# A change to a kernel

A Trainium2 kernel in Tile for eight cores. Each change is traced through the code before it is run; then its result is given, and at the end why.

## The inputs

From the reference program:

~~~python
D_MODEL = 1024
BATCH = 1
SEQ = 512
DEPTH = 2
GRID_W = 64
CTX_LEN = 256
N_MIXERS = 2
N_HEADS = 16
N_KV_HEADS = 4
HEAD_DIM = 64
GROUP = N_HEADS // N_KV_HEADS
Q_WIDTH = N_HEADS * HEAD_DIM
KV_WIDTH = N_KV_HEADS * HEAD_DIM
WINDOW = 128
BLOCK = 128
SPAN = BLOCK + 2 * WINDOW
ROPE_BASE = 10000.0
AXIS_DIM = HEAD_DIM // 2
FOURIER_GROUPS = 4
FOURIER_GROUP_CH = D_MODEL // FOURIER_GROUPS
D_FF = 2816
N_MOD = 9
LN_EPS = 1e-5
ALPHA = (2.0 * DEPTH) ** 0.25
BETA = (8.0 * DEPTH) ** -0.25
NEG_INF = -1e30
N_ATTN_LAYERS = (DEPTH + N_MIXERS - 1) // N_MIXERS
N_FOURIER_LAYERS = (DEPTH + N_MIXERS - 2) // N_MIXERS
kernel_name = "hybrid_window_sink_gqa_fnet_macaron_deepnorm"
_drawn_inputs = setup_float32
def setup_float32(seed: int = 0) -> dict:
    key = jax.random.key(0)
    ks = jax.random.split(key, 16)
    def nrm(k, shape, s):
        return jax.random.normal(k, shape, jnp.float32) * s
    qkv_w = Q_WIDTH + 2 * KV_WIDTH
    return {
        "x": nrm(ks[0], (BATCH, SEQ, D_MODEL), 1.0),
        "c": nrm(ks[1], (BATCH, D_MODEL), 1.0),
        "ctx": nrm(ks[2], (BATCH, CTX_LEN, D_MODEL), 1.0),
        "c_ctx": nrm(ks[3], (D_MODEL,), 1.0),
        "mod_w": nrm(ks[4], (DEPTH, D_MODEL, N_MOD * D_MODEL), D_MODEL ** -0.5),
        "mod_b": nrm(ks[5], (DEPTH, N_MOD * D_MODEL), 0.02),
        "ln_g": 1.0 + nrm(ks[6], (DEPTH, 3, D_MODEL), 0.02),
        "ln_b": nrm(ks[7], (DEPTH, 3, D_MODEL), 0.02),
        "ffn_wi": nrm(ks[8], (DEPTH, 2, D_MODEL, 2 * D_FF), D_MODEL ** -0.5),
        "ffn_wo": nrm(ks[9], (DEPTH, 2, D_FF, D_MODEL), BETA * D_FF ** -0.5),
        "attn_wqkv": nrm(ks[10], (N_ATTN_LAYERS, D_MODEL, qkv_w), D_MODEL ** -0.5),
        "attn_bqkv": nrm(ks[11], (N_ATTN_LAYERS, qkv_w), 0.02),
        "attn_wo": nrm(ks[12], (N_ATTN_LAYERS, Q_WIDTH, D_MODEL), BETA * Q_WIDTH ** -0.5),
        "attn_sink": nrm(ks[13], (N_ATTN_LAYERS, N_HEADS), 1.0),
        "fourier_wo": nrm(ks[14], (N_FOURIER_LAYERS, D_MODEL, D_MODEL), BETA * D_MODEL ** -0.5),
    }
def setup_float32(seed=0):
    import zlib
    import numpy as np
    out = dict(_drawn_inputs(seed))
    spreads = {}
    factors = {'mod_b': 4.112, 'attn_bqkv': 8.0, 'attn_sink': 8.0}
    for name, (base, spread) in spreads.items():
        noise = np.random.default_rng([zlib.crc32(name.encode()), seed]).standard_normal(out[name].shape)
        drawn = base * np.exp(spread * noise) if base else spread * noise
        out[name] = __import__('jax').numpy.asarray(drawn.astype(out[name].dtype))
    for name, factor in factors.items():
        out[name] = (out[name] * factor).astype(out[name].dtype)
    return out
def setup_inputs():
    return {k: jnp.asarray(v).astype(jnp.bfloat16) for k, v in setup_float32(0).items()}
~~~

## The kernel

This version passes the check below. Parts that the changes do not touch are left out, as marked.

~~~python
import math
import ml_dtypes
import numpy as np
import concourse.bass as bass
import concourse.tile as tile
from concourse import mybir
BF = mybir.dt.bfloat16
F32 = mybir.dt.float32
I32 = mybir.dt.int32
ACT = mybir.ActivationFunctionType
ALU = mybir.AluOpType
AX = mybir.AxisListType
# ... lines 13 to 15 left out
ALPHA = 4.0 ** 0.25
EPS = 1e-5
NEG = -1e30
FJ = [(0, 128), (128, 128), (256, 96)]
# ... lines 20 to 28 left out
def _tables():
    bf = ml_dtypes.bfloat16
    ident = np.eye(128, dtype=np.float32)
    row, col = np.arange(128)[:, None], np.arange(128)[None, :]
# ... lines 33 to 44 left out
    small = np.concatenate([ident, upper, lower] + sels, axis=1).astype(bf)
# ... lines 46 to 63 left out
    return small, rope, csg, csl
def kernel(tc, ins, outs):
    nc = tc.nc
    out = outs[0]
    small_np, rope_np, csg_np, csl_np = _tables()
    small_d = nc.inline_tensor(small_np, name="tab_small")
# ... lines 70 to 76 stand in the diff
        for _ in range(n):
            if not pending:
                return
            for d in pending.pop(0)():
                tc.add_manual_dep(
                    d.ins, inst.ins.name,
                    mybir.DependencyInfo(mybir.DependencyClass.Sync, mybir.DependencyReason.DATA),
                    reason="spread the loads",
                )
    with (
        tc.sbuf_pool(name="const", bufs=1) as cp,
        tc.sbuf_pool(name="wts", bufs=2) as wp,
        tc.sbuf_pool(name="work", bufs=2) as wk,
# ... lines 90 to 111 stand in the diff
        ):
            sems = list(col.sems)
            def exchange(dst, src, **kw):
                sem = sems.pop(0)
# ... lines 116 to 124 stand in the diff
            m_lo = small[:, 256:384]
# ... lines 126 to 134 stand in the diff
                so = ins["ffn_wo"][l, i]
                def wi(t, off, c0, c1):
                    if k not in wi_t:
                        wi_t[k] = (wp.tile([128, 8, 352], BF, name="wa"), wp.tile([128, 8, 352], BF, name="wg"))
                    return [nc.sync.dma_start(out=wi_t[k][t][:, c0:c1, :],
                                              in_=si[:, c0:c1, bass.ds(pid * 352 + off, 352)])]
                def wo(j0, j1):
                    if k not in wo_t:
                        wo_t[k] = wp.tile([128, 3, 1024], BF, name="wo")
                    w = wo_t[k]
                    if j0 == 2:
# ... lines 146 to 152 stand in the diff
                return [nc.sync.dma_start(out=modw[:, c0:c1], in_=ins["mod_w"][l, :, c0:c1])]
            wqkv = cp.tile([128, 8, 256], BF, name="wqkv")
            wsrc = ins["attn_wqkv"][0].rearrange("(c p) f -> p c f", p=128)
            bqkv = cp.tile([128, 2], BF, name="bqkv")
            sink_b = cp.tile([128, 2], BF, name="sink_b")
            rope = cp.tile([128, 512], BF, name="rope")
            awo = cp.tile([128, 1024], BF, name="awo")
            csg = cp.tile([128, 2, 256], BF, name="csg")
            fwo = cp.tile([128, 1024], BF, name="fwo")
            ab = ins["attn_bqkv"][0]
            csl_box = []
            def load_csl(i):
                if not csl_box:
                    csl_box.append(cp.tile([128, 2, 4, 512], BF, name="csl", tag="x_raw"))
# ... lines 167 to 192 left out
            nc.scalar.activation(sc[:], cc[:], ACT.Silu)
            vecs = cp.tile([128, 3, 96], F32, name="vecs")
            def vec_T(i, rows):
                ps = misc_bank([128, 128], BF)
                nc.tensor.transpose(ps[:, 0:rows], vec_raw[0:rows, i, :], ident[0:rows, 0:rows])
                nc.vector.tensor_copy(vecs[:, i, 0:rows], ps[:, 0:rows])
            modv = [cp.tile([128, 72, 2], F32, name="modv0"), cp.tile([128, 72, 1], F32, name="modv1")]
            def mods_send(l, k0, k1, rx, nv):
                nk = k1 - k0
                ps = misc_bank([128, nk * nv])
                for k in range(nk):
# ... lines 204 to 211 stand in the diff
                red = wk.tile([128, nk * nv], F32, name="mod_red")
                nc.vector.tensor_reduce(red[:], rx[:].rearrange("p r f -> p f r"), axis=AX.X, op=ALU.add)
                nc.vector.tensor_tensor(dst, red[:].rearrange("p (k v) -> p k v", v=nv),
                                        vecs[:, l, k0:k1].unsqueeze(2).to_broadcast([128, nk, nv]), op=ALU.add)
# ... lines 216 to 222 stand in the diff
                for b in (b0, b0 + 1):
                    ps = mm_bank([128, 8, 128], BF)
                    for c in range(8):
                        nc.tensor.transpose(ps[:, c, :], x_raw[:, b, c * 128:(c + 1) * 128], ident)
                    if b % 2:
                        nc.vector.tensor_copy(xT[:, :, b, :], ps[:])
                    else:
                        nc.scalar.copy(xT[:, :, b, :], ps[:])
                for b in (b0, b0 + 1):
                    nc.vector.tensor_scalar(XA[:, :, b, :], xT[:, :, b, bass.ds(pidv * 16, 16)], ALPHA, None, op0=ALU.mult)
            def mod_x(b0, v, eng):
                for c, e in enumerate(eng):
                    o = xT[:, c, b0:b0 + 2, :]
                    if e == "A":
                        nc.scalar.activation(o, o, ACT.Identity, bias=modv[0][:, c, v:v + 1], scale=sc1[:, c, v:v + 1])
# ... lines 238 to 353 stand in the diff
            def lnrow(kind, l, i):
# ... lines 355 to 369 stand in the diff
                return t[:]
# ... lines 371 to 393 stand in the diff
            for k, l, i in ((1, 0, 1), (2, 1, 0)):
                for ls in load_ffn(k, l, i):
                    pending += ls
                if k == 2:
                    pending += [load_fourier, lambda: load_csl(0), lambda: load_csl(1)]
            for ls in load_ffn(3, 1, 1):
                pending += ls
# ... lines 401 to 428 stand in the diff
            qT = cp.tile([65, 4, 2, 128], BF, name="qT")
            kT = cp.tile([65, 6, 128], BF, name="kT")
# ... lines 431 to 438 stand in the diff
            oT = cp.tile([128, 4, 128], BF, name="oT")
            def qkv(b0, nb):
                n, T = nb * 16, nb * 128
                rhs = ag_rhs(b0)
                evs = {}
                for which in ((1, 0) if b0 < 4 else (1,)):
                    ps = mm_bank([128, T])
                    for c in range(8):
                        nc.tensor.matmul(ps[:], wqkv[:, c, which * 128:(which + 1) * 128], rhs(c), start=c == 0, stop=c == 7)
                    ev = wk.tile([128, nb, 8, 16], BF, name=f"qkv_ev{which}", tag=f"qkv_ev{which}")
# ... lines 449 to 451 left out
                for which in evs:
                    ev = evs[which]
                    evf = ev[:].rearrange("p b r t -> p (b r t)")
                    for h in ((0, 1) if which == 0 else (0,)):
# ... lines 456 to 460 left out
                        else:
                            rt = wk.tile([128, T], BF, name="rt", tag="rt")
                            nc.vector.tensor_tensor(rt[:], pr[:], rope[:, b0 * 128:b0 * 128 + T], op=ALU.mult)
                            nc.vector.tensor_tensor(dst, rt[0:64, :].rearrange("p (b t) -> p b t", b=nb),
                                                    rt[64:128, :].rearrange("p (b t) -> p b t", b=nb), op=ALU.add)
                    if which == 1:
                        pv = mm_bank([128, nb, 64], BF)
                        for b in range(nb):
                            nc.tensor.transpose(pv[:, b, :], ev[64:128, b].rearrange("p r t -> p (r t)"), ident[64:128, 64:128])
                        nc.scalar.copy(vt[:, b0:b0 + nb, 0:64], pv[:])
# ... lines 471 to 489 stand in the diff
                negm = negms[b]
                pm = misc_bank([65, 2, 128])
                for h in range(2):
                    nc.tensor.matmul(pm[:, h, :], negm[:, h, :], ident, start=True, stop=True)
                nc.scalar.copy(qT[64:65, b], pm[64:65])
                es = wk.tile([128, 2], F32, name="es")
                nc.vector.tensor_tensor(es[:], negm[:, :, 64], sink_b[:], op=ALU.add)
                qa = qT[:, b]
                PT = wk.tile([128, 5, 2, 128], BF, name="PT")
                for i0 in range(0, len(keys), 2):
# ... lines 500 to 512 left out
            def weigh(b):
                PT, es = probs.pop(b)
                keys = keys_of(b)
# ... lines 516 to 523 left out
                for h in range(2):
                    nc.vector.tensor_scalar(on[:, h, :], po[:, h, 0:64], den[:, h:h + 1], None, op0=ALU.mult)
                probs[b] = on
            def turn(b):
                on = probs.pop(b)
                pt = misc_bank([128, 128], BF)
                nc.tensor.transpose(pt[:], on[:].rearrange("p h d -> p (h d)"), ident)
                pump(nc.vector.tensor_copy(oT[:, b, :], pt[:]))
            def oT_rhs(b0, nb):
                return oT[:, b0:b0 + nb, :].rearrange("p b (r t) -> p r b t", r=8)
# ... lines 534 to 549 stand in the diff
            exp_scores(1)
            weigh(1)
            exp_scores(2)
            turn(1)
            gate_a = modvec(0, 5)
            proj(awo, oT_rhs(0, 2), 32, gate_a, rs_buf[0])
            scores_max(3)
# ... lines 557 to 586 stand in the diff
            csl = csl_box[0]
            AB = cp.tile([128, 4, 256], BF, name="AB")
            def dft_ch(b0, nb):
                fr = fr_buf[b0].rearrange("p r (c b t) -> p c b r t", c=2, b=nb)
                hc = wk.tile([128, 2, nb, 128], BF, name="hc")
                nc.vector.tensor_copy(hc[:, 0].rearrange("p b (r t) -> p b r t", r=8), fr[:, 0])
                nc.scalar.copy(hc[:, 1].rearrange("p b (r t) -> p b r t", r=8), fr[:, 1])
                for b in range(nb):
                    ps = mm_bank([128, 256])
                    for c in range(2):
                        nc.tensor.matmul(ps[:], hc[:, c, b, :], csg[:, c, :], start=c == 0, stop=c == 1)
                    if b % 2:
                        nc.vector.tensor_copy(AB[:, b0 + b, :], ps[:])
                    else:
# ... lines 601 to 609 stand in the diff
            gate2 = half_gate(1, 2, "g2")
            fT = cp.tile([128, 4, 128], BF, name="fT")
            for half in range(2):
                ps = mm_bank([128, 256])
                for i in range(8):
                    b, t = i // 2, i % 2
                    nc.tensor.matmul(ps[:], AB[:, b, t * 128:(t + 1) * 128], csl[:, t, b, half * 256:(half + 1) * 256],
                                     start=i == 0, stop=i == 7)
                nc.vector.tensor_copy(fT[:, half * 2:half * 2 + 2, :], ps[:].rearrange("p (b t) -> p b t", b=2))
            for half in range(2):
                proj(fwo, fT[:, half * 2:half * 2 + 2, :].rearrange("p b (r t) -> p r b t", r=8), 32, gate,
# ... lines 621 to 632 stand in the diff
                        nc.tensor.transpose(ps[:, c, :], h[:, c, :], ident)
                    o = wk.tile([n, 1024], BF, name="o_row", tag=f"o_row{n}", bufs=1)
                    nc.vector.tensor_copy(o[:, 0:512], ps[:, 0:4, :].rearrange("p c d -> p (c d)"))
                    nc.scalar.copy(o[:, 512:1024], ps[:, 4:8, :].rearrange("p c d -> p (c d)"))
                    fin_t = fin[b0 // 2]
                    exchange(fin_t[0:n], o[:], repeat="R p f -> S p R f")
                    for b in range(nb):
                        nc.sync.dma_start(
                            out=out[0, (b0 + b) * 128:(b0 + b + 1) * 128, :].rearrange("(r t) d -> t r d", r=8),
# ... lines 642 to 648 stand in the diff
~~~

## The check

Each version is built for the chip and then run in the instruction-level simulator with its race detector on. The run must end, and the outputs must be finite and agree with the reference within bounds. A version can fail by a data race, a semaphore race, a deadlock, NaN or inf, wrong values, a read of memory that it has not written, or a refusal by the build. The simulator fills memory that was never written with NaN and refuses most reads of bytes that still belong to an earlier tile. Tile gives a tile its slot at its first write; tiles of one tag take their slots in the order in which the code first writes them, while other ready work may be reordered; a deadlock over slots is found when the kernel is built. The race detector takes semaphore waits and drains, with what follows from them, as order. Queue order serves between TensorE's matmuls and transposes, except in the row-tile case below; on another engine it does not order a compute instruction's write after an earlier compute instruction's read, whatever the distance. It also counts as data races, when nothing orders them, two engines on one PSUM bank and 32-partition quadrant, reads included; two matmuls from different row tiles of one tiling mode into one bank and quadrant; and two Pool instructions in which different Q7 cores both read or both write the same 16 partitions, the cores being counted from each operand's start partition. A wait on an engine's compute instruction covers its earlier compute instructions. Most reads of SBUF or PSUM bytes last written under another tensor's name are refused, padding included.

## Change 1, to the kernel above

~~~diff
--- before.py
+++ after.py
@@ -70,7 +70,6 @@
     rope_d = nc.inline_tensor(rope_np, name="tab_rope")
     csg_d = nc.inline_tensor(csg_np, name="tab_csg")
     csl_d = nc.inline_tensor(csl_np, name="tab_csl")
-    pid = nc.sync.partition_id()
     pidv = nc.vector.partition_id()
     pending = []
     def pump(inst, n=1):
@@ -90,22 +89,21 @@
         tc.psum_pool(name="psum", bufs=1) as pp,
     ):
         def mm_bank(shape, dt=F32):
-            return pp.tile(shape, dt, name="mm", tag="mm", bufs=3)
-        def two_banks(shape, dt=F32):
-            return pp.tile(shape, dt, name="big", tag="big", bufs=2)
+            return pp.tile(shape, dt, name="mm", tag="mm", bufs=7)
         def misc_bank(shape, dt=F32):
             return pp.tile(shape, dt, name="misc", tag="misc", bufs=1)
         chunks = [(0, 2), (2, 2)]
         modw = cp.tile([128, 9216], BF, name="modw")
         fin = [modw[0:32, 0:8192].rearrange("p (r f) -> p r f", r=8), cp.tile([32, 8, 1024], BF, name="fin_1")[:]]
-        mod_rx = [cp.tile([128, 8, w], F32, name=f"mod_rx{i}") for i, w in enumerate((48, 96, 72))]
-        rs_buf = {b0: cp.tile([128, 8, nb * 128], BF, name=f"rs_{b0}")[:] for b0, nb in chunks + [(4, 2)]}
-        ag_buf = {b0: cp.tile([128, 8, nb * 128], BF, name=f"ag_{b0}")[:] for b0, nb in chunks + [(4, 2)]}
+        mod_rx = [cp.tile([128, 8, w], F32, name=f"mod_rx{i}") for i, w in enumerate((32, 16, 96, 72))]
+        rs_buf = {b0: [cp.tile([128, 8, nb * 64], BF, name=f"rs_{b0}_{i}")[:] for i in range(2)] for b0, nb in chunks + [(4, 2)]}
+        ag_buf = {b0: [cp.tile([128, 8, nb * 64], BF, name=f"ag_{b0}_{i}")[:] for i in range(2)] for b0, nb in chunks + [(4, 2)]}
         fr_buf = {b0: cp.tile([128, 8, nb * 32], BF, name=f"fr_{b0}")[:] for b0, nb in chunks}
         shared = fin + [t[:] for t in mod_rx]
-        for d in (rs_buf, ag_buf, fr_buf):
-            shared += list(d.values())
-        n_ex = 3 + 2 * (3 + 5 * len(chunks))
+        for d in (rs_buf, ag_buf):
+            shared += [t for v in d.values() for t in v]
+        shared += list(fr_buf.values())
+        n_ex = 4 + 4 + len(chunks) * 22
         with (
             tc.manual_schedule(),
             tc.collective(replica_groups=GROUPS, shared_outs=shared, sems=n_ex) as col,
@@ -116,9 +114,10 @@
                 inc = col.remote_dma_broadcast_einops(dst, src, remote_sem=sem, **kw)
                 col.wait_inc(sem, inc, acquire=[dst])
             cc = cp.tile([128, 2], BF, name="cc")
-            nc.scalar.dma_start(out=modw[:, 0:3072], in_=ins["mod_w"][0, :, 0:3072])
-            nc.scalar.dma_start(out=cc[:, 0:1], in_=ins["c"][0, :].unsqueeze(1))
-            nc.scalar.dma_start(out=cc[:, 1:2], in_=ins["c_ctx"][:].unsqueeze(1))
+            nc.sync.dma_start(out=modw[:, 0:2048], in_=ins["mod_w"][0, :, 0:2048])
+            nc.scalar.preload_act_table(ACT.Silu)
+            nc.sync.dma_start(out=cc[:, 0:1], in_=ins["c"][0, :].unsqueeze(1))
+            nc.sync.dma_start(out=cc[:, 1:2], in_=ins["c_ctx"][:].unsqueeze(1))
             small = cp.tile([128, 640], BF, name="small")
             ident = small[:, 0:128]
             m_up = small[:, 128:256]
@@ -126,9 +125,11 @@
             sel = [small[:, 384:512], small[:, 512:640]]
             x_raw = cp.tile([128, 6, 1024], BF, name="x_raw", tag="x_raw")
             vec_raw = cp.tile([96, 3, 128], BF, name="vec_raw")
+            nc.sync.dma_start(out=small[:, 0:128], in_=small_d[:, 0:128])
+            nc.sync.dma_start(out=x_raw[:, 4, :], in_=ins["ctx"][0, 0:128])
+            nc.sync.dma_start(out=x_raw[:, 5, :], in_=ins["ctx"][0, 128:256])
             nc.sync.dma_start(out=vec_raw[0:72, 0, :], in_=ins["mod_b"][0, :].rearrange("(k p) -> k p", p=128))
-            nc.sync.dma_start(out=small[:, 0:128], in_=small_d[:, 0:128])
-            nc.sync.dma_start(out=x_raw[:, 4:6, :], in_=ins["ctx"][0].rearrange("(b p) d -> p b d", p=128))
+            pid = nc.sync.partition_id()
             wi_t, wo_t = {}, {}
             def load_ffn(k, l, i):
                 si = ins["ffn_wi"][l, i].rearrange("(c p) f -> p c f", p=128)
@@ -146,7 +147,7 @@
                         return [nc.sync.dma_start(out=w[0:96, 2, :], in_=so[256:352, :])]
                     return [nc.sync.dma_start(out=w[:, j0, :], in_=so[j0 * 128:(j0 + 1) * 128, :])]
                 parts = [lambda t=t, off=off, c0=c0: wi(t, off, c0, c0 + 4)
-                         for c0 in (0, 4) for t, off in ((1, 2816), (0, 0))]
+                         for t, off in ((1, 2816), (0, 0)) for c0 in (0, 4)]
                 return parts, [lambda j=j: wo(j, j + 1) for j in range(3)]
             ls_i, ls_o = load_ffn(0, 0, 0)
             def load_mod(l, c0, c1):
@@ -204,8 +205,9 @@
                     nc.tensor.matmul(ps[:, k * nv:(k + 1) * nv], modw[:, (k0 + k) * 128:(k0 + k + 1) * 128],
                                      sc[:, 0:nv], start=True, stop=True)
                 tx = cp.tile([128, nk * nv], F32, name=f"mod_tx{l}_{k0}")
-                nc.vector.tensor_copy(tx[:], ps[:])
+                cpy = nc.vector.tensor_copy(tx[:], ps[:])
                 exchange(rx[:], tx[:], repeat="R p f -> S p R f")
+                return cpy
             def mods_recv(l, k0, k1, rx, nv):
                 nk = k1 - k0
                 dst = modv[l][:, k0:k1, :]
@@ -216,7 +218,7 @@
             def modvec(l, j, v=0):
                 return modv[l][:, j * 8:(j + 1) * 8, v]
             xT = cp.tile([128, 8, 6, 128], BF, name="xT")
-            XA = cp.tile([128, 8, 6, 16], BF, name="XA")
+            XA = cp.tile([128, 8, 6, 16], F32, name="XA")
             sc1 = cp.tile([128, 8, 2], F32, name="sc1")
             g_half = cp.tile([128, 8, 2], F32, name="g_half")
             def prep_x(b0):
@@ -238,116 +240,120 @@
                     else:
                         g = nc.vector if e == "V" else nc.gpsimd
                         g.tensor_scalar(o, o, sc1[:, c, v:v + 1], modv[0][:, c, v:v + 1], op0=ALU.mult, op1=ALU.add)
-            def evac_pair(k, src, ps, c, gate):
-                d0 = src[:, :, c, :]
-                d1 = src[:, :, c + 1, :]
-                i0 = ps[:, 0, :].rearrange("p (s t) -> p s t", s=8)
-                i1 = ps[:, 1, :].rearrange("p (s t) -> p s t", s=8)
-                if k == 1:
-                    nc.scalar.activation(d0, i0, ACT.Identity, scale=gate[:, c:c + 1])
-                    return nc.scalar.activation(d1, i1, ACT.Identity, scale=gate[:, c + 1:c + 2])
-                nc.scalar.activation(d0, i0, ACT.Identity, scale=gate[:, c:c + 1])
-                return nc.vector.tensor_scalar(d1, i1, gate[:, c + 1:c + 2], None, op0=ALU.mult)
+            def evac(c, src, ps, gate):
+                d = src[:, :, c % 4, :]
+                i = ps.rearrange("p (s t) -> p s t", s=8)
+                if c % 2:
+                    return nc.vector.tensor_scalar(d, i, gate[:, c:c + 1], None, op0=ALU.mult)
+                return nc.scalar.activation(d, i, ACT.Identity, scale=gate[:, c:c + 1])
             def run(hooks, p):
                 for f in hooks.get(p, ()):
                     f()
+            def reduce_out(n, gate, rs_dst, matmuls, loads, hooks):
+                T = 8 * n
+                for half in range(2):
+                    src = wk.tile([128, 8, 4, n], BF, name="rs_src", tag=f"rs_src{n}", bufs=3)
+                    for c in range(half * 4, half * 4 + 4):
+                        ps = mm_bank([128, T])
+                        matmuls(ps, c)
+                        last = evac(c, src, ps[:], gate)
+                        run(hooks, f"d{c}")
+                    exchange(rs_dst[half], src[:].rearrange("p s c t -> p s (c t)"), rearrange="R p S f -> S p R f")
+                pump(last, loads)
             def ffn(wid, rhs, n, gate, rs_dst, hooks={}, loads=4):
                 T = 8 * n
                 wa, wg = wi_t[wid]
                 wo = wo_t[wid]
                 hid = wk.tile([128, 3, T], BF, name="hid", tag=f"hid{n}")
                 for j, (f0, m) in enumerate(FJ):
-                    ps = mm_bank([128, 2, T])
-                    for t, w in ((1, wg), (0, wa)):
-                        for c in range(8):
-                            nc.tensor.matmul(ps[0:m, t, :], w[:, c, f0:f0 + m], rhs(c), start=c == 0, stop=c == 7)
+                    pg = mm_bank([128, T])
+                    for c in range(8):
+                        nc.tensor.matmul(pg[0:m, :], wg[:, c, f0:f0 + m], rhs(c), start=c == 0, stop=c == 7)
                     sg = wk.tile([128, T], BF, name="sg", tag=f"sg{n}")
-                    nc.scalar.activation(sg[0:m, :], ps[0:m, 1, :], ACT.Silu)
-                    nc.vector.tensor_tensor(hid[0:m, j, :], ps[0:m, 0, :], sg[0:m, :], op=ALU.mult)
-                    run(hooks, f"u{j}")
-                src = wk.tile([128, 8, 8, n], BF, name="rs_src", tag=f"rs_src{n}")
-                for half in range(2):
-                    ps = two_banks([128, 2, 2, 256])
-                    for cp2 in range(2):
-                        c0 = half * 4 + cp2 * 2
-                        for q in range(2):
-                            c = c0 + q
-                            for j, (f0, m) in enumerate(FJ):
-                                nc.tensor.matmul(ps[:, cp2, q, 0:T], wo[0:m, j, c * 128:(c + 1) * 128], hid[0:m, j, :],
-                                                 start=j == 0, stop=j == 2)
-                        last = evac_pair(cp2 + half * 2, src, ps[:, cp2, :, 0:T], c0, gate)
-                        run(hooks, f"d{half * 2 + cp2}")
-                exchange(rs_dst, src[:].rearrange("p s c t -> p s (c t)"), rearrange="R p S f -> S p R f")
-                pump(last, loads)
-            def proj(wo, rhs_ap, n, gate, rs_dst, loads=2):
-                T = 8 * n
-                src = wk.tile([128, 8, 8, n], BF, name="rs_src", tag=f"rs_src{n}")
-                for cp2 in range(4):
-                    ps = mm_bank([128, 2, T])
-                    for q in range(2):
-                        c = cp2 * 2 + q
-                        nc.tensor.matmul(ps[:, q, :], wo[:, c * 128:(c + 1) * 128], rhs_ap, start=True, stop=True)
-                    last = evac_pair(cp2, src, ps, cp2 * 2, gate)
-                exchange(rs_dst, src[:].rearrange("p s c t -> p s (c t)"), rearrange="R p S f -> S p R f")
-                pump(last, loads)
-            def bc(v, n):
-                return v.unsqueeze(2).to_broadcast([128, 8, n])
+                    nc.scalar.activation(sg[0:m, :], pg[0:m, :], ACT.Silu)
+                    run(hooks, f"g{j}")
+                    pa = mm_bank([128, T])
+                    for c in range(8):
+                        nc.tensor.matmul(pa[0:m, :], wa[:, c, f0:f0 + m], rhs(c), start=c == 0, stop=c == 7)
+                    run(hooks, f"a{j}")
+                    nc.vector.tensor_tensor(hid[0:m, j, :], pa[0:m, :], sg[0:m, :], op=ALU.mult)
+                    run(hooks, f"h{j}")
+                def matmuls(ps, c):
+                    for j, (f0, m) in enumerate(FJ):
+                        nc.tensor.matmul(ps[:], wo[0:m, j, c * 128:(c + 1) * 128], hid[0:m, j, :],
+                                         start=j == 0, stop=j == 2)
+                reduce_out(n, gate, rs_dst, matmuls, loads, hooks)
+            def proj(wo, rhs_ap, n, gate, rs_dst, loads=2, hooks={}):
+                def matmuls(ps, c):
+                    nc.tensor.matmul(ps[:], wo[:, c * 128:(c + 1) * 128], rhs_ap, start=True, stop=True)
+                reduce_out(n, gate, rs_dst, matmuls, loads, hooks)
             def layer_norm(rx, n, xa, prm, h_out, keep=True):
-                W = 8 * n
+                W = 4 * n
                 zz = wk.tile([128, 8, 2, n], BF, name="zz", tag=f"zz{n}")
                 z = zz[:, :, 0, :]
-                box = []
-                def gather():
-                    s1 = wk.tile([128, 4, W], BF, name="s1", tag=f"s1{n}", bufs=1)
-                    nc.vector.tensor_tensor(s1[:], rx[:, 0:4, :], rx[:, 4:8, :], op=ALU.add)
+                box = {}
+                def gather(i):
+                    r = rx[i]
+                    cs = slice(i * 4, i * 4 + 4)
+                    s1 = wk.tile([128, 4, W], BF, name="s1", tag=f"s1{n}")
+                    nc.vector.tensor_tensor(s1[:], r[:, 0:4, :], r[:, 4:8, :], op=ALU.add)
                     s2 = wk.tile([128, 2, W], BF, name="s2", tag=f"s2{n}")
                     nc.vector.tensor_tensor(s2[:], s1[:, 0:2, :], s1[:, 2:4, :], op=ALU.add)
                     s3 = wk.tile([128, W], BF, name="s3", tag=f"s3{n}")
                     nc.vector.tensor_tensor(s3[:], s2[:, 0, :], s2[:, 1, :], op=ALU.add)
-                    nc.vector.tensor_tensor(z, s3[:].rearrange("p (c t) -> p c t", c=8), xa, op=ALU.add)
-                    nc.scalar.activation(zz[:, :, 1, :], z, ACT.Square)
+                    nc.vector.tensor_tensor(z[:, cs], s3[:].rearrange("p (c t) -> p c t", c=4), xa[:, cs], op=ALU.add)
+                    nc.scalar.activation(zz[:, cs, 1, :], z[:, cs], ACT.Square)
                 def stats():
                     ps = misc_bank([128, 2, n])
-                    box.append(ps)
+                    box["ps"] = ps
                     for c in range(8):
                         nc.tensor.matmul(ps[:], ones[:], zz[:, c], start=c == 0, stop=c == 7)
-                def finish():
-                    mu, e2 = box[0][:, 0, :], box[0][:, 1, :]
-                    v = wk.tile([128, n], F32, name="v", tag=f"v{n}")
-                    t = wk.tile([128, n], F32, name="t", tag=f"t{n}")
-                    y = wk.tile([128, n], F32, name="y", tag=f"y{n}")
-                    m = wk.tile([128, n], F32, name="m", tag=f"m{n}")
-                    yb = wk.tile([128, 2, n], BF, name="yb", tag=f"yb{n}")
+                def rdev():
+                    mu, e2 = box["ps"][:, 0, :], box["ps"][:, 1, :]
+                    v, t, y, m, mr = (wk.tile([128, n], F32, name=f"ln_{k}", tag=f"ln_{k}{n}") for k in "vtymr")
                     nc.vector.tensor_copy(m[:], mu)
-                    nc.vector.scalar_tensor_tensor(v[:], mu, -1.0, m[:], op0=ALU.mult, op1=ALU.mult)
-                    nc.vector.tensor_tensor(v[:], v[:], e2, op=ALU.add)
-                    nc.vector.tensor_scalar(v[:], v[:], 0.0, EPS, op0=ALU.max, op1=ALU.add)
+                    nc.vector.tensor_tensor(t[:], m[:], m[:], op=ALU.mult)
+                    nc.vector.scalar_tensor_tensor(v[:], e2, EPS, t[:], op0=ALU.add, op1=ALU.subtract)
+                    nc.vector.tensor_scalar(v[:], v[:], EPS, None, op0=ALU.max)
                     nc.vector.tensor_scalar(y[:].bitcast(I32), v[:].bitcast(I32), -0.5, 1597463007.0, op0=ALU.mult, op1=ALU.add)
-                    for it in range(2):
-                        nc.vector.scalar_tensor_tensor(t[:], y[:], -0.5, y[:], op0=ALU.mult, op1=ALU.mult)
-                        nc.vector.tensor_tensor(t[:], t[:], v[:], op=ALU.mult)
-                        nc.vector.scalar_tensor_tensor(y[:] if it == 0 else yb[:, 0, :], t[:], 1.5, y[:], op0=ALU.add, op1=ALU.mult)
-                    nc.vector.tensor_tensor(yb[:, 1, :], m[:], yb[:, 0, :], op=ALU.mult)
-                    zn = wk.tile([128, 8, n], BF, name="zn", tag=f"zn{n}")
-                    nc.vector.tensor_tensor(zn[:], z, yb[:, 0:1, :].to_broadcast([128, 8, n]), op=ALU.mult)
-                    nc.vector.tensor_tensor(zn[:], zn[:], yb[:, 1:2, :].to_broadcast([128, 8, n]), op=ALU.subtract)
+                    nc.vector.tensor_tensor(t[:], y[:], y[:], op=ALU.mult)
+                    nc.vector.tensor_tensor(t[:], t[:], v[:], op=ALU.mult)
+                    nc.vector.scalar_tensor_tensor(t[:], t[:], -10.0 / 3.0, t[:], op0=ALU.add, op1=ALU.mult)
+                    nc.vector.scalar_tensor_tensor(y[:], t[:], 5.0, y[:], op0=ALU.add, op1=ALU.mult)
+                    nc.vector.tensor_tensor(mr[:], m[:], y[:], op=ALU.mult)
+                    box["y"], box["mr"] = y, mr
+                def apply():
+                    y, mr = box["y"], box["mr"]
                     G, B, GA, BA = prm
-                    hb = wk.tile([128, 8, n], BF, name="hb", tag=f"hb{n}")
-                    nc.vector.tensor_tensor(hb[:], zn[:], bc(G, n), op=ALU.mult)
-                    h_out(hb, B)
+                    zn = wk.tile([128, 8, n], F32, name="zn", tag=f"zn{n}")
+                    hb = wk.tile([128, 8, n], F32, name="hb", tag=f"hb{n}")
+                    H = [slice(0, 4), slice(4, 8)]
+                    def row(v):
+                        return v[:].unsqueeze(1).to_broadcast([128, 4, n])
+                    def col(v, cs):
+                        return v[:, cs].unsqueeze(2).to_broadcast([128, 4, n])
+                    for cs in H:
+                        nc.vector.tensor_tensor(zn[:, cs], z[:, cs], row(y), op=ALU.mult)
+                    for cs in H:
+                        nc.vector.tensor_tensor(zn[:, cs], zn[:, cs], row(mr), op=ALU.subtract)
+                    for cs in H:
+                        nc.vector.tensor_tensor(hb[:, cs], zn[:, cs], col(G, cs), op=ALU.mult)
+                    for i, cs in enumerate(H):
+                        h_out(i, hb[:, cs], col(B, cs))
                     if keep:
-                        nc.gpsimd.tensor_tensor(zn[:], zn[:], bc(GA, n), op=ALU.mult)
-                        nc.gpsimd.tensor_tensor(xa, zn[:], bc(BA, n), op=ALU.add)
-                return gather, stats, finish
+                        for cs in H:
+                            nc.gpsimd.tensor_tensor(zn[:, cs], zn[:, cs], col(GA, cs), op=ALU.mult)
+                            nc.gpsimd.tensor_tensor(xa[:, cs], zn[:, cs], col(BA, cs), op=ALU.add)
+                return lambda: gather(0), lambda: gather(1), stats, rdev, apply
             def ln_ag(b0, nb, prm):
                 n = nb * 16
-                h = wk.tile([128, 8, n], BF, name="h", tag=f"h{n}")
-                def h_out(hb, B):
-                    nc.vector.tensor_tensor(h[:], hb[:], bc(B, n), op=ALU.add)
-                    exchange(ag_buf[b0], h[:].rearrange("p c t -> p (c t)"), repeat="R p f -> S p R f")
+                def h_out(i, hb, B):
+                    h = wk.tile([128, 4, n], BF, name="h", tag=f"h{n}", bufs=4)
+                    nc.vector.tensor_tensor(h[:], hb, B, op=ALU.add)
+                    exchange(ag_buf[b0][i], h[:].rearrange("p c t -> p (c t)"), repeat="R p f -> S p R f")
                 return layer_norm(rs_buf[b0], n, xa_of(b0, nb), prm, h_out)
-            def hooked(steps, at=("u0", "u1", "u1")):
-                hooks = {}
+            def hooked(steps, at=("a0", "a0", "a1", "h1", "h2", "d0"), extra={}):
+                hooks = {k: list(v) for k, v in extra.items()}
                 for p, f in zip(at, steps):
                     hooks.setdefault(p, []).append(f)
                 return hooks
@@ -355,15 +361,16 @@
                 o = (48 if kind == "b" else 0) + (l * 3 + i) * 8
                 return vecs[:, 2, o:o + 8]
             def ln_params(l, i, ml, mj, v, nm):
-                p = cp.tile([128, 2, 8], F32, name=f"lnp_{nm}")
-                pb = cp.tile([128, 4, 8], BF, name=f"lnpb_{nm}")
+                p = cp.tile([128, 4, 8], F32, name=f"lnp_{nm}")
                 g, b = lnrow("g", l, i), lnrow("b", l, i)
-                nc.vector.scalar_tensor_tensor(pb[:, 0], modvec(ml, 3 * mj + 1, v), 1.0, g, op0=ALU.add, op1=ALU.mult)
-                nc.vector.scalar_tensor_tensor(p[:, 1], modvec(ml, 3 * mj + 1, v), 1.0, b, op0=ALU.add, op1=ALU.mult)
-                nc.vector.tensor_tensor(pb[:, 1], p[:, 1], modvec(ml, 3 * mj, v), op=ALU.add)
-                nc.vector.tensor_scalar(pb[:, 2], g, ALPHA, None, op0=ALU.mult)
-                nc.vector.tensor_scalar(pb[:, 3], b, ALPHA, None, op0=ALU.mult)
-                return pb[:, 0], pb[:, 1], pb[:, 2], pb[:, 3]
+                t = wk.tile([128, 8], F32, name="lnp_t")
+                nc.vector.tensor_scalar(t[:], modvec(ml, 3 * mj + 1, v), 1.0, None, op0=ALU.add)
+                nc.vector.tensor_tensor(p[:, 1], t[:], b, op=ALU.mult)
+                nc.vector.scalar_tensor_tensor(p[:, 0], t[:], 0.375, g, op0=ALU.mult, op1=ALU.mult)
+                nc.vector.tensor_tensor(p[:, 1], p[:, 1], modvec(ml, 3 * mj, v), op=ALU.add)
+                nc.vector.tensor_scalar(p[:, 2], g, 0.375 * ALPHA, None, op0=ALU.mult)
+                nc.vector.tensor_scalar(p[:, 3], b, ALPHA, None, op0=ALU.mult)
+                return p[:, 0], p[:, 1], p[:, 2], p[:, 3]
             def half_gate(l, j, nm):
                 t = cp.tile([128, 8], F32, name=f"gate_{nm}")
                 nc.vector.tensor_scalar(t[:], modvec(l, 3 * j + 2), 0.5, None, op0=ALU.mult)
@@ -371,23 +378,23 @@
             def xa_of(b0, nb):
                 return XA[:, :, b0:b0 + nb, :].rearrange("p c b t -> p c (b t)")
             def ag_rhs(b0):
-                t = ag_buf[b0].rearrange("p r (c t) -> p c r t", c=8)
-                return lambda c: t[:, c]
+                t = [v.rearrange("p r (c t) -> p c r t", c=4) for v in ag_buf[b0]]
+                return lambda c: t[c // 4][:, c % 4]
+            cpy = mods_send(0, 0, 16, mod_rx[0], 2)
+            prep_x(4)
             vec_T(0, 72)
-            prep_x(4)
-            mods_send(0, 0, 24, mod_rx[0], 2)
-            for f in ls_i + ls_o:
-                f()
-            nc.sync.dma_start(out=x_raw[:, 0:2, :], in_=ins["x"][0, 0:256, :].rearrange("(b p) d -> p b d", p=128))
-            load_mod(0, 3072, 6144)
-            load_mod(0, 6144, 9216)
-            nc.sync.dma_start(out=vec_raw[0:48, 2, :], in_=ins["ln_g"].rearrange("l i (k p) -> (l i k) p", p=128))
-            nc.sync.dma_start(out=vec_raw[48:96, 2, :], in_=ins["ln_b"].rearrange("l i (k p) -> (l i k) p", p=128))
-            nc.sync.dma_start(out=x_raw[:, 2:4, :], in_=ins["x"][0, 256:512, :].rearrange("(b p) d -> p b d", p=128))
-            mods_recv(0, 0, 24, mod_rx[0], 2)
+            def load_x(b):
+                return [nc.sync.dma_start(out=x_raw[:, b:b + 2, :],
+                                          in_=ins["x"][0, b * 128:b * 128 + 256, :].rearrange("(b p) d -> p b d", p=128))]
+            def load_ln():
+                return [nc.sync.dma_start(out=vec_raw[0:48, 2, :], in_=ins["ln_g"].rearrange("l i (k p) -> (l i k) p", p=128)),
+                        nc.sync.dma_start(out=vec_raw[48:96, 2, :], in_=ins["ln_b"].rearrange("l i (k p) -> (l i k) p", p=128))]
+            pending += [ls_i[0], ls_i[1], lambda: load_mod(0, 2048, 3072), ls_i[2], ls_i[3], lambda: load_x(0)] + ls_o
+            pump(cpy, len(pending))
+            mods_recv(0, 0, 16, mod_rx[0], 2)
             nc.vector.tensor_scalar(sc1[:], modv[0][:, 8:16, :], 1.0, None, op0=ALU.add)
             mod_x(4, 1, "VAVGVAVV")
-            nc.vector.tensor_scalar(g_half[:], modv[0][:, 16:24, :], 0.5, None, op0=ALU.mult)
+            pending += [lambda: load_mod(0, 3072, 6144), lambda: load_mod(0, 6144, 9216), load_ln, lambda: load_x(2)]
             pending += [load_kv, load_attn_small, load_q, lambda: [nc.sync.dma_start(out=awo[:], in_=ins["attn_wo"][0])],
                         lambda: [nc.sync.dma_start(out=vec_raw[0:72, 1, :], in_=ins["mod_b"][1, :].rearrange("(k p) -> k p", p=128))]]
             pending += [lambda i=i: load_mod(1, i * 2304, (i + 1) * 2304) for i in range(4)]
@@ -401,28 +408,30 @@
             def rhs0(b0):
                 v = xT[:, :, b0:b0 + 2, :].rearrange("p c b (r t) -> p c r b t", r=8)
                 return lambda c: v[:, c]
-            def mod_a():
-                mod_x(0, 0, "VAVVVAVG")
-            def mod_b():
-                mod_x(2, 0, "VAVVVAVG")
-            ffn(0, rhs0(4), 32, g_half[:, :, 1], rs_buf[4], {"u1": [lambda: prep_x(0), mod_a]}, loads=0)
+            def gate_recv():
+                mods_recv(0, 16, 24, mod_rx[1], 2)
+                nc.vector.tensor_scalar(g_half[:], modv[0][:, 16:24, :], 0.5, None, op0=ALU.mult)
             prm = {}
-            def more_mods():
-                mods_send(0, 24, 72, mod_rx[1], 2)
-                vec_T(2, 96)
-            def more_mods2():
-                mods_recv(0, 24, 72, mod_rx[1], 2)
+            def params0():
+                mods_recv(0, 24, 72, mod_rx[2], 2)
                 prm["c"] = ln_params(0, 0, 0, 1, 1, "c")
                 prm["f1"] = ln_params(0, 0, 0, 1, 0, "f1")
-            ln_c = []
-            def ln_c_gather():
-                more_mods()
-                more_mods2()
-                ln_c.extend(ln_ag(4, 2, prm["c"]))
-                ln_c[0]()
-            ffn(0, rhs0(0), 32, g_half[:, :, 0], rs_buf[0],
-                {"u0": [ln_c_gather], "u1": [lambda: ln_c[1](), lambda: ln_c[2]()], "u2": [lambda: prep_x(2), mod_b]}, loads=4)
-            ffn(0, rhs0(2), 32, g_half[:, :, 0], rs_buf[2], hooked(ln_ag(0, 2, prm["f1"])), loads=6)
+            ffn(0, rhs0(4), 32, g_half[:, :, 1], rs_buf[4], {
+                "a0": [lambda: mods_send(0, 16, 24, mod_rx[1], 2)],
+                "a1": [gate_recv], "h1": [lambda: prep_x(0)], "h2": [lambda: mod_x(0, 0, "VAVGVAVG")]}, loads=4)
+            ffn(0, rhs0(0), 32, g_half[:, :, 0], rs_buf[0], {
+                "a1": [lambda: mods_send(0, 24, 72, mod_rx[2], 2), lambda: vec_T(2, 96)],
+                "h0": [lambda: prep_x(2)], "h1": [lambda: mod_x(2, 0, "AGAGAGAV")],
+                "d3": [params0]}, loads=5)
+            late = {}
+            def mk(nm, b0, p):
+                late[nm] = ln_ag(b0, 2, prm[p])
+            mk("c", 4, "c")
+            mk("a", 0, "f1")
+            C, A = late["c"], late["a"]
+            ffn(0, rhs0(2), 32, g_half[:, :, 0], rs_buf[2], {
+                "g0": [C[0], C[1]], "a0": [C[2]], "h0": [C[3], C[4]],
+                "h1": [A[0], A[1]], "a2": [A[2]], "h2": [A[3], A[4]]}, loads=4)
             bq = cp.tile([128, 2], F32, name="bq")
             nc.vector.tensor_scalar(bq[:, 0:1], bqkv[:, 0:1], 0.125, None, op0=ALU.mult)
             nc.vector.tensor_copy(bq[:, 1:2], bqkv[:, 1:2])
@@ -431,8 +440,6 @@
             nc.gpsimd.memset(kT[64:65, :, :], 1.0)
             vt = cp.tile([128, 6, 65], BF, name="vt")
             nc.gpsimd.memset(vt[:, :, 64:65], 1.0)
-            one_row = cp.tile([1, 128], BF, name="one_row")
-            nc.gpsimd.memset(one_row[:], 1.0)
             negms = [cp.tile([128, 2, 65], BF, name=f"negm{b}") for b in range(4)]
             for t in negms:
                 nc.gpsimd.memset(t[:], 0.0)
@@ -471,19 +478,25 @@
             def keys_of(b):
                 return [4, 5] + [k for k in (b - 1, b, b + 1) if 0 <= k < 4]
             def scores_max(b):
-                keys = keys_of(b)
-                nk = len(keys) * 128
+                win = keys_of(b)[2:]
+                per = 1 if len(win) == 3 else 2
+                mx = wk.tile([128, 2, 2], F32, name="mx")
+                pc = mm_bank([128, 2, 256])
                 for h in range(2):
-                    ps = two_banks([128, 1024])
-                    q = qT[0:64, b, h, :]
-                    nc.tensor.matmul(ps[:, 0:256], q, kT[0:64, 4:6, :], start=True, stop=True)
-                    for wi, kb in enumerate(keys[2:]):
-                        o = 256 + 128 * wi
-                        if kb != b:
-                            nc.tensor.matmul(ps[:, o:o + 128], ident, m_lo if kb < b else m_up, start=True, stop=False)
-                        nc.tensor.matmul(ps[:, o:o + 128], q, kT[0:64, kb, :], start=kb == b, stop=True)
-                    nc.tensor.matmul(ps[:, nk:nk + 1], one_row[:], sink_b[0:1, h:h + 1], start=True, stop=True)
-                    nc.vector.tensor_reduce(negms[b][:, h, 64:65], ps[:, 0:nk + 1], axis=AX.X, op=ALU.max, negate=True)
+                    nc.tensor.matmul(pc[:, h, :], qT[0:64, b, h, :], kT[0:64, 4:6, :], start=True, stop=True)
+                nc.vector.tensor_reduce(mx[:, 0, :], pc[:], axis=AX.X, op=ALU.max)
+                for h0 in range(0, 2, per):
+                    pw = mm_bank([128, per, len(win) * 128])
+                    for h in range(h0, h0 + per):
+                        for wi, kb in enumerate(win):
+                            o = pw[:, h - h0, wi * 128:wi * 128 + 128]
+                            if kb != b:
+                                nc.tensor.matmul(o, ident, m_lo if kb < b else m_up, start=True, stop=False)
+                            nc.tensor.matmul(o, qT[0:64, b, h, :], kT[0:64, kb, :], start=kb == b, stop=True)
+                    nc.vector.tensor_reduce(mx[:, 1, h0:h0 + per], pw[:], axis=AX.X, op=ALU.max)
+                nc.vector.tensor_tensor(mx[:, 0, :], mx[:, 0, :], mx[:, 1, :], op=ALU.max)
+                nc.vector.tensor_tensor(mx[:, 0, :], mx[:, 0, :], sink_b[:], op=ALU.max)
+                nc.vector.tensor_scalar(negms[b][:, :, 64], mx[:, 0, :], -1.0, None, op0=ALU.mult)
             probs = {}
             def exp_scores(b):
                 keys = keys_of(b)
@@ -534,16 +547,17 @@
             lnb = ln_ag(2, 2, prm["f1"])
             qkv(4, 2)
             lnb[0]()
+            lnb[1]()
             qkv(0, 2)
-            lnb[1]()
+            lnb[2]()
+            lnb[3]()
+            lnb[4]()
             scores_max(0)
-            lnb[2]()
             vec_T(1, 72)
+            mods_send(1, 0, 72, mod_rx[3], 1)
             exp_scores(0)
-            mods_send(1, 0, 72, mod_rx[2], 1)
             weigh(0)
             turn(0)
-            mods_recv(1, 0, 72, mod_rx[2], 1)
             qkv(2, 2)
             scores_max(1)
             scores_max(2)
@@ -557,30 +571,30 @@
             weigh(2)
             exp_scores(3)
             turn(2)
+            mods_recv(1, 0, 72, mod_rx[3], 1)
             prm["at"] = ln_params(0, 1, 0, 2, 0, "at")
             weigh(3)
             turn(3)
             lna = ln_ag(0, 2, prm["at"])
             proj(awo, oT_rhs(2, 2), 32, gate_a, rs_buf[2])
-            lna[0]()
+            for f in lna:
+                f()
             gate = half_gate(0, 2, "f2")
             prm["f2"] = ln_params(0, 2, 1, 0, 0, "f2")
             gate1 = half_gate(1, 0, "g1")
             prm["g1"] = ln_params(1, 0, 1, 1, 0, "g1")
-            lna[1]()
-            lna[2]()
             ffn(1, ag_rhs(0), 32, gate, rs_buf[0], hooked(ln_ag(2, 2, prm["at"])))
             ffn(1, ag_rhs(2), 32, gate, rs_buf[2], hooked(ln_ag(0, 2, prm["f2"])))
             def ln_fr(b0, nb):
                 n = nb * 16
                 h = wk.tile([128, 4, 2, 2 * n], BF, name="hf", tag=f"hf{n}")
-                def h_out(hb, B):
+                def h_out(i, hb, B):
                     for d in range(2):
-                        nc.vector.tensor_tensor(h[:, :, d, :].rearrange("p g (c t) -> p g c t", c=2),
-                                                hb[:].rearrange("p (g c) t -> p g c t", g=4),
-                                                B.rearrange("p (g c) -> p g c", g=4).unsqueeze(3).to_broadcast([128, 4, 2, n]),
-                                                op=ALU.add)
-                    exchange(fr_buf[b0], h[:].rearrange("p g d f -> p (g d) f"), rearrange="R p S f -> S p R f")
+                        nc.vector.tensor_tensor(h[:, 2 * i:2 * i + 2, d, :].rearrange("p g (c t) -> p g c t", c=2),
+                                                hb.rearrange("p (g c) t -> p g c t", g=2),
+                                                B.rearrange("p (g c) t -> p g c t", g=2), op=ALU.add)
+                    if i == 1:
+                        exchange(fr_buf[b0], h[:].rearrange("p g d f -> p (g d) f"), rearrange="R p S f -> S p R f")
                 return layer_norm(rs_buf[b0], n, xa_of(b0, nb), prm["g1"], h_out)
             ffn(2, ag_rhs(0), 32, gate1, rs_buf[0], hooked(ln_ag(2, 2, prm["f2"])))
             ffn(2, ag_rhs(2), 32, gate1, rs_buf[2], hooked(ln_fr(0, 2)), loads=5)
@@ -601,9 +615,11 @@
                         nc.scalar.copy(AB[:, b0 + b, :], ps[:])
             lnf = ln_fr(2, 2)
             lnf[0]()
+            lnf[1]()
             dft_ch(0, 2)
-            lnf[1]()
             lnf[2]()
+            lnf[3]()
+            lnf[4]()
             prm["fo"] = ln_params(1, 1, 1, 2, 0, "fo")
             dft_ch(2, 2)
             gate = modvec(1, 5)
@@ -621,12 +637,14 @@
                      rs_buf[half * 2], loads=4)
             for f in ln_ag(0, 2, prm["fo"]):
                 f()
-            gl, bl = lnrow("g", 1, 2), lnrow("b", 1, 2)
+            gl = cp.tile([128, 8], F32, name="gl")
+            nc.vector.tensor_scalar(gl[:], lnrow("g", 1, 2), 0.375, None, op0=ALU.mult)
+            gl, bl = gl[:], lnrow("b", 1, 2)
             def ln_out(b0, nb):
                 n = nb * 16
-                h = wk.tile([128, 8, n], BF, name="h", tag=f"h{n}")
-                def h_out(hb, B):
-                    nc.vector.tensor_tensor(h[:], hb[:], bc(B, n), op=ALU.add)
+                h = wk.tile([128, 8, n], BF, name="ho", tag=f"ho{n}")
+                def h_out(i, hb, B):
+                    nc.vector.tensor_tensor(h[:, i * 4:i * 4 + 4], hb, B, op=ALU.add)
                 def send():
                     ps = mm_bank([n, 8, 128], BF)
                     for c in range(8):
@@ -642,7 +660,7 @@
                             in_=fin_t[b * 16:(b + 1) * 16])
                 return (*layer_norm(rs_buf[b0], n, xa_of(b0, nb), (gl, bl, None, None), h_out, keep=False), send)
             ffn(3, ag_rhs(0), 32, gate2, rs_buf[0], hooked(ln_ag(2, 2, prm["fo"])))
-            ffn(3, ag_rhs(2), 32, gate2, rs_buf[2], hooked(ln_out(0, 2), ("u0", "u1", "u1", "u2")))
+            ffn(3, ag_rhs(2), 32, gate2, rs_buf[2], hooked(ln_out(0, 2), ("a0", "a0", "a1", "h1", "h2", "d7")))
             for f in ln_out(2, 2):
                 f()
             assert not pending, len(pending)
~~~

### Trace

1. Hunks in order.
 - `pid` moves below the first loads.
 - PSUM tags: `mm` goes to 7 buffers and `big` disappears; `misc` stays at 1.
 - `mod_rx` becomes four tiles; `rs_buf` and `ag_buf` are split into channel halves; `n_ex` changes.
 - First loads move to the sync queue, with an activation-table preload.
 - `load_ffn` part order changes; `mods_send` returns its copy; `XA` becomes F32.
 - `evac`, `reduce_out`, `ffn`, `proj` and `layer_norm` are rewritten (tags `rs_src`, `zn`, `hb`, `h`, `ln_*`).
 - `ln_params` becomes all F32, with a factor 0.375.
 - The startup order and layer-0 hooks change; `one_row` goes.
 - `scores_max` uses `mm` banks and `mx`.
 - The attention order changes; `ln_fr`, `ln_out` and `gl` are adapted.

2. Semaphores: does `sems.pop(0)` run out, or is one left over? `n_ex = 4 + 4 + 2*22 = 52`. `mods_send` runs 4 times. `reduce_out` sends 2 per call: 3 calls in ffn 0, 2 in each of ffn 1, 2 and 3, 2 in each of the two projections, so 13 calls and 26 sends. `ln_ag` sends 2 per call: c, a, lnb, at twice, f2 twice, fo twice, so 9 calls and 18. `ln_fr` sends only at `i == 1`, twice in all. `ln_out` sends `fin` twice. The sum is 4+26+18+2+2 = 52, one semaphore per exchange, so no wait can be met by another exchange's increment.

3. PSUM space: 7 + 1 = 8 banks of 2 KiB. The largest `mm` tiles are `[128,8,128]` BF and `[128,2,256]` F32, each 2048 bytes. `misc` at most holds `[65,2,128]` F32 or 96 F32 columns. All fit.

4. Slots of `misc`: can `stats` hold it while another `misc` user is emitted before `rdev`? In the default hooks, stats is at `a1` and rdev at `h1`, with nothing of `misc` between. In the third layer-0 ffn, `C[2]` at `a0` is followed by `C[3]` at `h0`; `A[2]` at `a2` by `A[3]` at `h2`. In attention `lnb[2]()` is followed at once by `lnb[3]()`. `vec_T` and `mods_send` read their bank immediately. No cycle. For `mm`, `pg` and `pa` are consumed in order, and hooks between `pa` and its multiply write no `mm` tile; `prep_x` runs only in `h` hooks.

5. Shapes of the halves. `src` is `[128,8,4,32]`, flattened to `[128,8,128]`; `rs_buf[b0][i]` is `[128,8,2*64=128]`. `h` is `[128,4,32]`, flat 128, matching `ag_buf`. `ag_rhs` gives `t[c // 4][:, c % 4]`: c=0 is half 0 slot 0, c=5 half 1 slot 1, c=7 half 1 slot 3. `evac` uses `c % 4` the same way. `mod_rx` widths 32, 16, 96, 72 match 16*2, 8*2, 48*2, 72*1.

6. Remote reuse: may a peer overwrite `rs_buf[0][0]` while this core still gathers from it? The peer's next send there follows matmuls over all eight `rhs(c)`, so over both halves from every core. This core sends its `h` only in `apply`, after `stats`, which reads all eight chunks of `zz`, hence after both gathers. For `ag_buf`, a peer sends anew after `stats` over rs data from every core, and this core's rs data follow `hid`, which follows all up matmuls. For `qkv`, `proj` needs `oT`, later on the same TensorE than the reads. The fourier projection needs all `AB`, hence `fr_buf` from all cores, sent after their gathers. Each reuse is preceded by an all-to-all dependency.

7. Startup loads. `mods_send(0,0,16)` reads modw columns 0 to 2047, exactly the first load. The pump on `cpy` then empties its list: four weight parts, modw 2048:3072, x blocks 0 and 1, three `wo` parts. `mods_send(0,16,24)` reads columns 2048 to 3071, already issued. `g_half` is passed as an AP early but `gate_recv` writes it at `a1`, before the first `evac`. `pid` is set before any `wi` closure runs.

8. Pending list: are later loads issued before their readers? After startup 4+5+4+7+10+7 = 37 entries. First ffn pumps 4: mod 3072:9216, ln rows, x 2:4, which the second ffn's hooks use. The second pumps 5 (attention weights, mod_b 1), the third 4 (modw for layer 1). Four turns and two projections pump 8, covering ffn 1's 7 entries. Ffn 1 pumps 8 more, so 9 of k=2's 10 are out, all weights, fourier and csl 0. Ffn 2's first call pumps csl 1 and three parts of k=3; the second pumps the remaining 4. The list is empty before the assert. `params0` at `d3` fills `prm` before `mk` reads it.

9. LayerNorm arithmetic: are the results scaled wrongly? `t = y*y*v`, then `(t - 10/3)*t`, then `(t + 5)*y`. At t = 1 this gives 8/3, and 0.375*8/3 = 1. The factor sits in `p[:, 0]`, `p[:, 2]` and `gl`, and the biases carry none. An initial error of about 3.4 percent shrinks cubically to about 1e-4. `v` is floored at EPS. Local `col` in `apply` shadows nothing in `exchange`, whose `col` binds in the kernel's scope. `scalar_tensor_tensor` with `e2` has one PSUM input and `t` in SBUF; the Trainium skill's PSUM page allows one.

10. `scores_max`. For b=0, `win` = [0,1], per 2, `pw` 512 columns; for b=1, three keys, per 1, 384 columns; b=3 like b=0. Could a `start=True` break a neighbour's sum? By the Trainium skill's PSUM page it clears bits, not data, over the bank; each mask and score pair finishes before the next start, so no open sum is hit. `mx[:, 1]` is written for both heads before the max. `sink_b` is `[128,2]` and already serves all partitions in `es`. The negated result lands in column 64.

11. Engines and orders. Pool's arithmetic takes only SBUF operands (`zn`, `xa`, `xT` among them), with equal start partitions. `zn` is rewritten by Pool after DVE reads, a tracked dependency. In `ln_fr`, `[128,2,2,32]` shapes agree on all three operands. In `ln_out`, six steps meet `("a0","a0","a1","h1","h2","d7")`; with five steps the final `d0` is unused. SBUF growth is about 1.5 KiB for `XA`, 2 KiB for `zn` and `hb`, 1 KiB for `ho`, against about 2 KiB less for `rs_src`; no sum is needed.

12. Names removed: `two_banks`, `one_row`, `bc` and `evac_pair` have no use left in printed lines; the left-out lines are stated as untouched and cannot be judged. `preload_act_table` is a builder call whose behaviour the printed lines do not show.

13. Weighing: no fault follows from any step. The riskiest new access is the half-wise remote overwrite of `rs_buf`, closed by `nc.tensor.matmul(ps[:], ones[:], zz[:, c], start=c == 0, stop=c == 7)`, which makes every sent `h` wait for both gathers. The forecast is that the version passes.

Verdict before the run: it passes the check (chance of passing: 82 in 100).

### Result

The version passed the check.

## Why change 1 passed

A near version was refused by the build:

~~~text
AssertionError: In a pool, same tags must have the same bufs, align_bytes and offset, but bufs 2 != 4 or align_bytes 32 != 32 or offset None != None for h32
~~~

From that version to this one:

~~~diff
--- before.py
+++ after.py
@@ -104,5 +104,5 @@
             shared += [t for v in d.values() for t in v]
         shared += list(fr_buf.values())
-        n_ex = 4 + 4 + len(chunks) * (5 * 2 + 4 * 2 + 2)
+        n_ex = 4 + 4 + len(chunks) * 22
         with (
             tc.manual_schedule(),
@@ -643,5 +643,5 @@
             def ln_out(b0, nb):
                 n = nb * 16
-                h = wk.tile([128, 8, n], BF, name="h", tag=f"h{n}")
+                h = wk.tile([128, 8, n], BF, name="ho", tag=f"ho{n}")
                 def h_out(i, hb, B):
                     nc.vector.tensor_tensor(h[:, i * 4:i * 4 + 4], hb, B, op=ALU.add)
~~~

The kernel could most easily have broken in the tag and semaphore bookkeeping of the halved exchanges.

`ln_ag` now makes its half tile with `tag=f"h{n}", bufs=4`. `ln_out` would have used the same tag for n = 32 with the pool default of 2. It instead writes `name="ho", tag=f"ho{n}"`, so each tag has one buffer count. The message states the rule: same tags in a pool must have the same bufs. Its `bufs 2 != 4 ... for h32` names the default of `ln_out` against the 4 of `ln_ag`.

The near version also had `4 + 4 + len(chunks) * (5 * 2 + 4 * 2 + 2)`, that is 48 semaphores. The code makes 52 exchanges: 4 `mods_send`, 26 from 13 `reduce_out` calls, 18 from 9 `ln_ag`, 2 from `ln_fr` and 2 into `fin`. All but the last `ffn`'s 2 and the `fin` pair, 48 in all, come before the first `ln_out` call, so the tag assertion came first. The next `sems.pop(0)` would likely have found an empty list (not run). `4 + 4 + len(chunks) * 22` gives 52.

Reuse of `rs_buf` by halves holds because each `h` follows `stats`, which reads both gathered halves. `acquire=[dst]` makes this core's later accesses of the buffer wait, not a peer's next send into it, so an order such as that data chain is needed.

The trace in hindsight. The forecast was right. Step 2 decided one half of it: its count of 52 recounts correctly, and 48 would have been too few. Step 4's "`prep_x` runs only in `h` hooks" is too wide, since `prep_x(4)` also runs at startup, before any `pg` or `pa`, and nothing turns on it.

The tag rule was not tested. Step 11 touches `ho` only as "1 KiB for `ho`", a space figure, and step 1 lists tags without comparing their `bufs`; so the refusal that the rename prevents was not foreseen.

Steps 3 to 10 recount correctly, among them 8 PSUM banks, 37 pending entries and 0.375*8/3 = 1. Step 12 leaves open whether left-out lines use `two_banks` and what `preload_act_table` does; the pass settles that no left-out line that runs needs the first, and that the second builds and runs in the simulator. It settles nothing about the chip.

To carry over. When a change gives one tile a new `bufs` count under a tag, check every other tile whose tag string expands to the same name. When an exchange is split in halves, recount the semaphore list call by call.
